# A change to a kernel

A Trainium2 kernel in Tile for eight cores. Each change is traced through the code before it is run; then its result is given, and at the end why.

## The inputs

From the reference program:

~~~python
D_MODEL = 2048
BATCH = 1
SEQ = 256
DEPTH = 2
N_A_LAYERS = DEPTH // 2
N_B_LAYERS = DEPTH - N_A_LAYERS
MLA_HEADS = 16
Q_LORA = 512
KV_LORA = 512
QK_NOPE = 128
QK_ROPE = 64
QK_HEAD = QK_NOPE + QK_ROPE
V_HEAD = 128
MLA_WIDTH = MLA_HEADS * V_HEAD
A_IN_COLS = Q_LORA + KV_LORA + QK_ROPE + MLA_WIDTH
ROPE_THETA = 10000.0
Q_BLOCK = 128
DIL_GROUPS = ((128, 1), (512, 4), (2048, 16))
N_GROUPS = 3
DIL_HEADS = 16
DIL_HEAD_DIM = 128
DIL_WIDTH = DIL_HEADS * DIL_HEAD_DIM
B_Q_COLS = N_GROUPS * DIL_WIDTH
B_IN_COLS = B_Q_COLS + DIL_WIDTH
KV_SHARED_COLS = 2 * N_GROUPS * DIL_WIDTH
LOOKBACK = 128
BAND_BLK = 128
ALIBI_MAX = 8.0
EPS = 1e-6
NEG_INF = -1e30
kernel_name = "yoco_mla_dilated_alibi_hybrid"
_drawn_inputs = setup_float32
def setup_float32(seed: int = 0) -> dict:
    key = jax.random.key(0)
    ks = jax.random.split(key, 20)
    f32 = jnp.float32
    def w(k, shape, fan_in):
        return jax.random.normal(k, shape, f32) * (fan_in ** -0.5)
    def gain(k, shape):
        return 1.0 + 0.02 * jax.random.normal(k, shape, f32)
    nA, nB = N_A_LAYERS, N_B_LAYERS
    return {
        "x": jax.random.normal(ks[0], (BATCH, SEQ, D_MODEL), f32),
        "a_ln": gain(ks[1], (nA, D_MODEL)),
        "a_w_in": w(ks[2], (nA, D_MODEL, A_IN_COLS), D_MODEL),
        "a_ln_q": gain(ks[3], (nA, Q_LORA)),
        "a_w_q_up": w(ks[4], (nA, Q_LORA, MLA_HEADS * QK_HEAD), Q_LORA),
        "a_ln_kv": gain(ks[5], (nA, KV_LORA)),
        "a_w_kv_up": w(ks[6], (nA, KV_LORA, MLA_HEADS * (QK_NOPE + V_HEAD)), KV_LORA),
        "a_q_norm": gain(ks[7], (nA, QK_HEAD)),
        "a_k_norm": gain(ks[8], (nA, QK_HEAD)),
        "a_w_o": w(ks[9], (nA, MLA_WIDTH, D_MODEL), MLA_WIDTH),
        "kv_ln": gain(ks[10], (D_MODEL,)),
        "kv_w": w(ks[11], (D_MODEL, KV_SHARED_COLS), D_MODEL),
        "kv_k_norm": gain(ks[12], (N_GROUPS, DIL_HEAD_DIM)),
        "b_ln": gain(ks[13], (nB, D_MODEL)),
        "b_w_in": w(ks[14], (nB, D_MODEL, B_IN_COLS), D_MODEL),
        "b_q_norm": gain(ks[15], (nB, N_GROUPS, DIL_HEAD_DIM)),
        "b_w_o": w(ks[16], (nB, DIL_WIDTH, D_MODEL), DIL_WIDTH),
    }
def setup_float32(seed=0):
    import zlib
    import numpy as np
    out = dict(_drawn_inputs(seed))
    spreads = {}
    factors = {'a_ln': 8.0,
     'a_ln_q': 8.0,
     'a_ln_kv': 8.0,
     'a_q_norm': 8.0,
     'a_k_norm': 8.0,
     'kv_ln': 8.0,
     'kv_k_norm': 8.0,
     'b_ln': 8.0,
     'b_q_norm': 8.0}
    for name, (base, spread) in spreads.items():
        noise = np.random.default_rng([zlib.crc32(name.encode()), seed]).standard_normal(out[name].shape)
        drawn = base * np.exp(spread * noise) if base else spread * noise
        out[name] = __import__('jax').numpy.asarray(drawn.astype(out[name].dtype))
    for name, factor in factors.items():
        out[name] = (out[name] * factor).astype(out[name].dtype)
    return out
def setup_inputs():
    return {k: jnp.asarray(v).astype(jnp.bfloat16) for k, v in setup_float32(0).items()}
~~~

## The kernel

This version passes the check below. Parts that the changes do not touch are left out, as marked.

~~~python
import math
import ml_dtypes
import numpy as np
import concourse.bass as bass
from concourse import mybir
F32 = mybir.dt.float32
F16 = mybir.dt.float16
BF = mybir.dt.bfloat16
ACT = mybir.ActivationFunctionType
ALU = mybir.AluOpType
AX = mybir.AxisListType.X
GROUPS = [list(range(8))]
EPS = 1e-6
NB = 2
KT = 16
DILS = (1, 4, 16)
NEG = -1e30
DEPTH = 4
def input_shard_spec():
    return {}
def _tables():
    p = np.arange(128)
    ident = np.eye(128, dtype=np.float32)
    half = 32
# ... lines 25 to 34 left out
    mask_a = np.where(rel >= 0, 0.0, NEG).astype(np.float32)
    slopes = 2.0 ** (-8.0 * np.arange(1, 17, dtype=np.float32) / 16.0)
    valid = [(rel >= 0) & (rel % d == 0) & (rel // d <= 128) for d in DILS]
    bias = np.empty((8, 128, 2, 3, 256), np.float32)
# ... lines 39 to 44 left out
def kernel(tc, ins, outs):
    nc = tc.nc
    out = outs[0]
    V, S, T, G = nc.vector, nc.scalar, nc.tensor, nc.gpsimd
# ... lines 49 to 53 left out
    with ExitStack() as es:
        wp = es.enter_context(tc.sbuf_pool(name="weights", bufs=1))
        ap = es.enter_context(tc.sbuf_pool(name="acts", bufs=1))
        sp = es.enter_context(tc.sbuf_pool(name="small", bufs=2))
# ... lines 58 to 60 left out
        po = es.enter_context(tc.psum_pool(name="ps_o", bufs=1))
# ... lines 62 to 65 left out
        def A(shape, dt, name):
            return ap.tile(shape, dt, name=name)
        def W(shape, name, tag=None):
            return wp.tile(shape, BF, name=name, tag=tag or name)
        def tiny(n, name, dt=F32):
            return sp.tile([128, n], dt, name=name, tag=name)
        payc = [A([128, 258], BF, f"payc{b}") for b in range(NB)]
        evc = [A([128, 8, 258], BF, f"evc{b}") for b in range(NB)]
        payo = [A([128, 2, 128], F16, f"payo{b}") for b in range(NB)]
# ... lines 75 to 81 left out
        payg = [A([128, 2, 128], F16, f"payg{b}") for b in range(NB)]
# ... lines 83 to 89 left out
        def gather(ev, pay):
            sem = next(sem_it)
            inc = cc.remote_dma_broadcast_einops(ev, pay, remote_sem=sem, repeat="R p f -> S p R f")
            cc.wait_inc(sem, inc, acquire=[ev])
# ... lines 94 to 99 left out
        mask_a = cb[:, 128:384]
        xt = ap.tile([128, NB, 2048], BF, name="xt", tag="xt")
        w_in = ins["a_w_in"][0].rearrange("(k p) c -> p k c", p=128)
        wc = W([128, KT, 128], "wc", "wc")
        wkv = W([128, 4, 512], "wkv")
# ... lines 105 to 107 left out
        def ldx(b, h):
            nc.sync.dma_start(out=xt[:, b, 1024 * h:1024 * h + 1024], in_=x_d[b * 128:(b + 1) * 128, 1024 * h:1024 * h + 1024])
# ... lines 110 to 112 left out
        def ldv(nm, row, n):
            v_d = ins[nm]
            src = v_d[:, :] if nm == "kv_k_norm" else (v_d[0] if len(v_d.shape) > 1 else v_d[:])
            if len(src.shape) == 1:
                src = src.rearrange("(k p) -> k p", p=128)
            nc.sync.dma_start(out=vec[row:row + n, :], in_=src)
# ... lines 119 to 131 left out
        def ld(dst, src):
            i = nc.sync.dma_start(out=dst, in_=src)
            if len(chain) >= DEPTH:
                tc.add_manual_dep(i.ins, chain[-DEPTH].ins.name,
                                  mybir.DependencyInfo(mybir.DependencyClass.Sync, mybir.DependencyReason.DATA))
            chain.append(i)
        wp_ = W([128, KT, 64], "wp_")
        wg = W([128, KT, 256], "wg", "wg")
# ... lines 140 to 155 left out
        sl = bass.ds(pid * 256, 256)
        def load_b(dst, src):
            for q in range(4):
                ks = slice(4 * q, 4 * q + 4)
                ld(dst[:, ks], src[:, ks])
# ... lines 161 to 172 left out
        V.tensor_copy(id32[:], idb)
        id16 = A([128, 128], F16, "id16")
        V.tensor_copy(id16[:], idb)
        id16q = A([128, 128], F16, "id16q")
        V.tensor_scalar(out=id16q[:], in0=idb, scalar1=0.25, scalar2=None, op0=ALU.mult)
        ones = A([128, 1], BF, "ones")
        V.memset(ones[:], 1.0)
# ... lines 180 to 184 left out
        def rsqrt(dst, src, bias=0.0):
            t = sp.tile([128, 8], F32, name="lnt", tag="lnt")
            n = src.shape[-1]
            S.activation(t[:, 0:n], src, ACT.Ln, bias=bias)
            S.activation(dst, t[:, 0:n], ACT.Exp, scale=-0.5)
        def silu_pre(gps, r, tag):
            nr = tiny(1, "nr")
            V.tensor_scalar(out=nr[:], in0=r, scalar1=-1.0, scalar2=None, op0=ALU.mult)
            e = sp.tile([128, 256], F32, name="sil_e", tag="sil_e", bufs=1)
            S.activation(e[:], gps, ACT.Exp, scale=nr[:])
            V.tensor_scalar(out=e[:], in0=e[:], scalar1=1.0, scalar2=1e18, op0=ALU.add, op1=ALU.min)
            S.activation(e[:], e[:], ACT.Ln)
            S.activation(e[:], e[:], ACT.Exp, scale=-1.0)
            sg = sp.tile([128, 256], F16, name="sil_g", tag="sil_g")
            V.scalar_tensor_tensor(out=sg[:], in0=gps, scalar=r, in1=e[:], op0=ALU.mult, op1=ALU.mult)
            return sg
        def silu_T(sg, dst):
            ps = pt.tile([128, 2, 128], F16, name="sil_p", tag="tp")
            for j in range(2):
                T.transpose(ps[:, j, :], sg[:, 128 * j:128 * j + 128], id16[:])
            S.copy(dst, ps[:])
        xT = ap.tile([128, KT, 256], BF, name="xT", tag="xT")
        wch = W([128, KT, 128], "wch", "wch")
        wcl = W([128, KT, 128], "wcl", "wcl")
        wph = W([128, KT, 64], "wph", "wc")
        wg16 = wg[:].bitcast(F16)
        zt = sp.tile([128, 768], F32, name="zt", tag="sbuf_s")
        zb = zt[:, 0:256].bitcast(BF)
        V.memset(zb, 0.0)
        sgA = A([128, NB, 2, 128], F16, "sgA")
        krope = A([128, NB, 64], F32, "krope")
        khi = A([128, 3, 256], BF, "khi")
        klo = A([128, 3, 256], BF, "klo")
        vA = A([128, NB, 2, 128], F16, "vA")
        xsT = A([128, 2, 256], F32, "xsT")
        e1s, rxs, ixs, spes, rxq = [], [], [], [], []
        for b in range(NB):
            e1s.append(A([128, 1], F32, f"e1_{b}"))
            rxs.append(A([128, 1], F32, f"rx_{b}"))
            ixs.append(A([128, 1], F32, f"ix_{b}"))
            rxq.append(A([128, 1], F32, f"rxq_{b}"))
            spes.append(A([128, 1], F32, f"spe_{b}"))
        def ropef(dst, src, b, nh):
            c = rope_c[b].unsqueeze(1).to_broadcast([128, nh, 64])
            s0 = rope_s[b][:, 0:32].unsqueeze(1).to_broadcast([128, nh, 32])
            s1 = rope_s[b][:, 32:64].unsqueeze(1).to_broadcast([128, nh, 32])
            t1 = sp.tile([128, 2, 64], F32, name="rp1", tag="rp1")
            t2 = sp.tile([128, 2, 64], F32, name="rp2", tag="rp2")
            V.tensor_tensor(out=t1[:, 0:nh, :], in0=src, in1=c, op=ALU.mult)
            V.tensor_tensor(out=t2[:, 0:nh, 0:32], in0=src[:, :, 32:64], in1=s0, op=ALU.mult)
            V.tensor_tensor(out=t2[:, 0:nh, 32:64], in0=src[:, :, 0:32], in1=s1, op=ALU.mult)
            V.tensor_tensor(out=dst, in0=t1[:, 0:nh, :], in1=t2[:, 0:nh, :], op=ALU.add)
        def warm(n, z):
            wz = pm.tile([128, 512], F32, name="warm", tag="mm")
            for i in range(n):
                T.matmul(wz[:], z[:, 0:128], z, start=True, stop=True)
        gst = {}
        KORD = list(range(2, KT)) + [0, 1]
        KORD2 = list(range(4, KT)) + [2, 3, 0, 1]
        def split_wc():
            for k in (0, 1):
                pr = sp.tile([128, 128], F32, name="wcp", tag="kn", bufs=2)
# ... lines 247 to 251 left out
            for k in KORD2[:-2]:
                if k > 3:
                    S.activation(wch[:, k, :], wc[:, k, :], ACT.Copy, scale=gT[:, k:k + 1])
                V.scalar_tensor_tensor(out=wcl[:, k, :], in0=wc[:, k, :], scalar=gT[:, k:k + 1],
                                       in1=wch[:, k, :], op0=ALU.mult, op1=ALU.subtract)
        def split_wp():
            prs = []
            for h in range(2):
                ks = slice(8 * h, 8 * h + 8)
                pr = sp.tile([128, 768], F32, name="wpr", tag="sbuf_s")
                pv_ = pr[:, 0:512].rearrange("p (k c) -> p k c", k=8)
                V.tensor_tensor(out=pv_, in0=wp_[:, ks, :], in1=gT[:, ks].unsqueeze(2).to_broadcast([128, 8, 64]), op=ALU.mult)
                prs.append(pv_)
            for h in range(2):
                ks = slice(8 * h, 8 * h + 8)
                S.copy(wph[:, ks, :], prs[h])
            for h in range(2):
                ks = slice(8 * h, 8 * h + 8)
                V.tensor_tensor(out=wp_[:, ks, :], in0=prs[h], in1=wph[:, ks, :], op=ALU.subtract)
        def split_wg(eng):
            for k in range(KT):
                if eng == "pool" and k % 8 >= 3:
                    G.tensor_scalar(out=wg16[:, k, :], in0=wg[:, k, :], scalar1=gT[:, k:k + 1], scalar2=1.0, op0=ALU.mult, op1=ALU.mult)
                if eng == "dve" and k % 8 < 3:
                    V.tensor_scalar(out=wg16[:, k, :], in0=wg[:, k, :], scalar1=gT[:, k:k + 1], scalar2=None, op0=ALU.mult)
        def vec_A():
            pv = po.tile([128, 16], BF, name="pvA", tag="o")
            T.transpose(pv[:], vecA[:], cb[0:16, 0:16])
            V.tensor_copy(gT[:, 0:16], pv[:])
        def vec_rest():
            pv = po.tile([128, 46], BF, name="pv", tag="o")
            T.transpose(pv[:], vec[:], cb[0:46, 0:46])
            V.tensor_copy(gT[:, 16:62], pv[:])
            nc.gpsimd.tensor_copy(lnc[:], gT[:, bass.ds(pidp + 48, 1)])
            nc.gpsimd.tensor_copy(gown[:, 0, :], gT[:, bass.ds(pidp * 2 + 16, 2)])
            nc.gpsimd.tensor_copy(gown[:, 1, :], gT[:, bass.ds(pidp * 2 + 32, 2)])
        def x_T(b, qs=range(4)):
            tk = slice(128 * b, 128 * b + 128)
            for q in qs:
                ps = pt.tile([128, 4, 128], BF, name="xps", tag="tp")
                for i in range(4):
                    k = 4 * q + i
                    T.transpose(ps[:, i, :], xt[:, b, 128 * k:128 * k + 128], idb)
                if q % 2:
                    V.tensor_copy(xT[:, 4 * q:4 * q + 4, tk], ps[:])
                else:
                    S.copy(xT[:, 4 * q:4 * q + 4, tk], ps[:])
        def a_stage1(b):
            tk = slice(128 * b, 128 * b + 128)
            cps = pm.tile([128, 128], F32, name="cps", tag="mm")
            for k in KORD:
                T.matmul(cps[:], wch[:, k, :], xT[:, k, tk], start=(k == 2), stop=False)
                T.matmul(cps[:], wcl[:, k, :], xT[:, k, tk], start=False, stop=(k == 1))
            sq = sp.tile([128, 128], BF, name="csq", tag="csq", bufs=1)
            S.activation(sq[:], cps[:], ACT.Square)
            V.tensor_scalar(out=payc[b][:, 0:128], in0=cps[:], scalar1=lnc[:], scalar2=None, op0=ALU.mult)
            V.scalar_tensor_tensor(out=payc[b][:, 128:256], in0=cps[:], scalar=lnc[:], in1=payc[b][:, 0:128],
                                   op0=ALU.mult, op1=ALU.subtract)
            gst["sq", b] = sq
        def a_stage1b(b):
            ssp = po.tile([128, 1], F32, name="ssp", tag="o")
            T.matmul(ssp[:], gst["sq", b][:], ones[:], start=True, stop=True)
            V.tensor_copy(payc[b][:, 256:257], ssp[:])
            V.tensor_tensor(out=payc[b][:, 257:258], in0=ssp[:], in1=payc[b][:, 256:257], op=ALU.subtract)
            gather(evc[b][:], payc[b][:])
        def x_stats(b):
            ssx = tiny(2, "ssx")
            for h in range(2):
                junk = sp.tile([128, 768], F32, name="xsq", tag="sbuf_s")
                S.activation(junk[:, 0:512].bitcast(BF), xt[:, b, 1024 * h:1024 * h + 1024], ACT.Square, accum_out=ssx[:, h:h + 1])
            V.tensor_tensor(out=ixs[b][:], in0=ssx[:, 0:1], in1=ssx[:, 1:2], op=ALU.add)
            V.tensor_scalar(out=ixs[b][:], in0=ixs[b][:], scalar1=1.0 / 2048, scalar2=EPS, op0=ALU.mult, op1=ALU.add)
            V.tensor_scalar(out=e1s[b][:], in0=ixs[b][:], scalar1=EPS, scalar2=None, op0=ALU.mult)
            rsqrt(rxs[b][:], ixs[b][:])
            V.tensor_scalar(out=rxq[b][:], in0=rxs[b][:], scalar1=192 ** -0.5, scalar2=None, op0=ALU.mult)
        def a_kpe(b):
            tk = slice(128 * b, 128 * b + 128)
            kps = pm.tile([128, 64], F32, name="kps", tag="mm")
            for k in range(KT):
                T.matmul(kps[:], xT[:, k, tk], wph[:, k, :], start=(k == 0), stop=False)
                T.matmul(kps[:], xT[:, k, tk], wp_[:, k, :], start=False, stop=(k == KT - 1))
            junk2 = sp.tile([128, 64], BF, name="pesq", tag="pesq", bufs=1)
            S.activation(junk2[:], kps[:], ACT.Square, scale=rxq[b][:], accum_out=spes[b][:])
            kg = sp.tile([128, 1, 64], F32, name="kg", tag="kg")
            V.scalar_tensor_tensor(out=kg[:, 0, :], in0=kps[:], scalar=rxs[b][:], in1=gB[:, 1, 128:192], op0=ALU.mult, op1=ALU.mult)
            ropef(krope[:, b:b + 1, :], kg[:], b, 1)
        def a_gate(b):
            tk = slice(128 * b, 128 * b + 128)
            gps = pm.tile([128, 256], F32, name="gps", tag="mm")
            for k in range(KT):
                T.matmul(gps[:], xT[:, k, tk], wg16[:, k, :], start=(k == 0), stop=(k == KT - 1))
            gst["gps", b] = gps
        def a_silu(b):
            gst[b] = silu_pre(gst["gps", b][:], rxs[b][:], f"A{b}")
        def a_gate_T(b):
            tk = slice(128 * b, 128 * b + 128)
            silu_T(gst[b], sgA[:, b])
            ps = pt.tile([128, 2, 128], BF, name="xsp", tag="tp")
            for j in range(2):
                T.transpose(ps[:, j, :], xs[:, b, 128 * j:128 * j + 128], idb)
            V.tensor_scalar(out=xsT[:, :, tk], in0=ps[:], scalar1=1.0 / 16, scalar2=None, op0=ALU.mult)
        def softmax(parts, n):
            ms, ss, res = [], [], []
            for ps, scale, bia in parts:
                s = sp.tile([128, 768], F32, name="sbuf_s", tag="sbuf_s")
                dst = s[:, 0:n].rearrange("p (g k) -> p g k", g=ps.shape[1]) if len(ps.shape) == 3 else s[:, 0:n]
                m = tiny(1, "mx")
                if scale is None:
                    V.tensor_tensor(out=dst, in0=ps, in1=bia, op=ALU.add)
                else:
                    V.scalar_tensor_tensor(out=dst, in0=ps, scalar=scale, in1=bia, op0=ALU.mult, op1=ALU.add)
                V.tensor_reduce(out=m[:], in_=s[:, 0:n], axis=AX, op=ALU.max, negate=True)
                ms.append(m)
                ss.append(s)
            dens = []
            for s, m in zip(ss, ms):
                den = tiny(1, "den")
                P = sp.tile([128, 768], F16, name="P", tag="P")
                S.activation(P[:, 0:n], s[:, 0:n], ACT.Exp, bias=m[:], accum_out=den[:])
                dens.append((P, den))
            for P, den in dens:
                V.reciprocal(den[:], den[:])
                dg = sp.tile([128, 128], F16, name="dg", tag="dg")
                V.tensor_scalar(out=dg[:], in0=id16[:], scalar1=den[:], scalar2=None, op0=ALU.mult)
                res.append((P, dg))
            return res
        def p_transpose(P, dg, n):
            PT = sp.tile([128, 768], F16, name="PT", tag="PT")
            nt = n // 128
            step = 3 if nt == 6 else 4
            for s0 in range(0, nt, step):
                s1 = min(nt, s0 + step)
                pp = pt.tile([128, 512], F32, name="ptp", tag="tp")
                for s in range(s0, s1):
                    T.matmul(pp[:, 128 * (s - s0):128 * (s - s0) + 128], P[:, 128 * s:128 * s + 128], dg[:],
                             start=True, stop=True)
                if s0 == 0:
                    V.tensor_copy(PT[:, 128 * s0:128 * s1], pp[:, 0:128 * (s1 - s0)])
                else:
                    S.copy(PT[:, 128 * s0:128 * s1], pp[:, 0:128 * (s1 - s0)])
            return PT
        def pv_mul(PT, n, vtile, sg, dst):
            nt = n // 128
            o = po.tile([128, 128], F32, name="ops", tag="o")
            for s in range(nt):
                T.matmul(o[:], vtile(s), PT[:, 128 * s:128 * s + 128], start=(s == 0), stop=(s == nt - 1))
            V.scalar_tensor_tensor(out=dst, in0=o[:], scalar=1.0 / 64, in1=sg, op0=ALU.mult, op1=ALU.mult)
        class A2:
            def __init__(self, b):
                self.b = b
                self.nk = 128 * (b + 1)
                self.R = tiny(8, "R")
                self.sst = tiny(4, "sst")
            def kv(self):
                b = self.b
                self.kvps = kvps = pm.tile([128, 2, 256], F32, name="kvps", tag="mm")
                for i in range(4):
                    for hl in range(2):
                        T.matmul(kvps[:], evc[b][:, 4 + i, 128 * hl:128 * hl + 128], wkv[:, i, :],
                                 start=(i == 0 and hl == 0), stop=(i == 3 and hl == 1))
            def pre(self):
                b = self.b
                red = tiny(2, "red")
                V.tensor_reduce(out=red[:], in_=evc[b][:, :, 256:258].rearrange("p (t r) o -> p t r o", t=2),
                                axis=mybir.AxisListType.XY, op=ALU.add)
                self.it = it = tiny(2, "it")
                V.tensor_scalar(out=it[:], in0=red[:], scalar1=1.0 / 512, scalar2=e1s[b][:], op0=ALU.mult, op1=ALU.add)
                self.tq = tiny(1, "tq")
                V.tensor_scalar(out=self.tq[:], in0=it[:, 0:1], scalar1=192 * EPS, scalar2=None, op0=ALU.mult)
                self.w = w = tiny(1, "w")
                V.tensor_scalar(out=w[:], in0=spes[b][:], scalar1=EPS, scalar2=it[:, 1:2], op0=ALU.add, op1=ALU.mult)
                self.rkv = rkv = tiny(1, "rkv")
                rsqrt(rkv[:], it[:, 1:2])
            def kvpost(self):
                b = self.b
                it, rkv, kvps = self.it, self.rkv, self.kvps
                R, sst = self.R, self.sst
                jq = sp.tile([128, 192], BF, name="jq", tag="jq", bufs=1)
                for j in range(2):
                    S.activation(jq[:, 0:128], kvps[:, j, 0:128], ACT.Square, scale=192 ** -0.5, accum_out=sst[:, 2 + j:3 + j])
                rsqrt(R[:, 2:4], sst[:, 2:4], self.w[:])
                self.kn = kn = sp.tile([128, 2, 128], F32, name="kn", tag="kn")
                self.kpe = kpe = sp.tile([128, 2, 64], F32, name="kpe", tag="kpe")
                V.tensor_scalar(out=R[:, 4:6], in0=R[:, 2:4], scalar1=it[:, 1:2], scalar2=rkv[:], op0=ALU.mult, op1=ALU.mult)
                for j in range(2):
                    V.scalar_tensor_tensor(out=kn[:, j, :], in0=kvps[:, j, 0:128], scalar=R[:, 2 + j:3 + j],
                                           in1=gB[:, 1, 0:128], op0=ALU.mult, op1=ALU.mult)
                for j in range(2):
                    V.tensor_scalar(out=kpe[:, j, :], in0=krope[:, b, :], scalar1=R[:, 4 + j:5 + j], scalar2=None, op0=ALU.mult)
            def vpost(self):
                S.activation(vA[:, self.b], self.kvps[:, :, 128:256], ACT.Copy, scale=self.rkv[:])
            def q(self):
                b = self.b
                self.qps = qps = pm.tile([128, 2, 192], F32, name="qps", tag="mm")
                for i in range(4):
                    for hl in range(2):
                        T.matmul(qps[:], evc[b][:, i, 128 * hl:128 * hl + 128], wq[:, i, :],
                                 start=(i == 0 and hl == 0), stop=(i == 3 and hl == 1))
            def qpost(self):
                b, qps = self.b, self.qps
                self.qg = qg = sp.tile([128, 2, 192], F32, name="qg", tag="qg", bufs=1)
                V.tensor_tensor(out=qg[:], in0=qps[:], in1=gB[:, 0, :].unsqueeze(1).to_broadcast([128, 2, 192]), op=ALU.mult)
                self.qpe = qpe = sp.tile([128, 2, 64], F32, name="qpe", tag="qpe", bufs=1)
                ropef(qpe[:], qg[:, :, 128:192], b, 2)
                jq = sp.tile([128, 192], BF, name="jq", tag="jq", bufs=1)
                for j in range(2):
                    S.activation(jq[:], qps[:, j, :], ACT.Square, accum_out=self.sst[:, j:j + 1])
                rsqrt(self.R[:, 0:2], self.sst[:, 0:2], self.tq[:])
            def tsplit(self, n0, n1, pe, hi, lo):
                ps = pt.tile([128, 3, 128], F32, name="qkp", tag="tp")
                T.transpose(ps[:, 0, :], n0, id32[:])
                T.transpose(ps[:, 1, :], n1, id32[:])
                T.transpose(ps[:, 2, :], pe[:].rearrange("p a b -> p (a b)"), id32[:])
                S.copy(hi, ps[:])
                V.tensor_tensor(out=lo, in0=ps[:], in1=hi, op=ALU.subtract)
            def tk(self):
                tk = slice(128 * self.b, 128 * self.b + 128)
                self.tsplit(self.kn[:, 0, :], self.kn[:, 1, :], self.kpe, khi[:, :, tk], klo[:, :, tk])
            def tq_(self):
                self.qhi = sp.tile([128, 3, 128], BF, name="qhi", tag="qhi", bufs=1)
                self.qlo = sp.tile([128, 3, 128], BF, name="qlo", tag="qlo", bufs=1)
                self.tsplit(self.qg[:, 0, 0:128], self.qg[:, 1, 0:128], self.qpe, self.qhi[:], self.qlo[:])
            def scores(self):
                nk, R = self.nk, self.R
                qhi, qlo = self.qhi, self.qlo
                sc2 = psc.tile([128, 2, 512], F32, name="scA", tag="sc")
                for j in range(2):
                    sc = sc2[:, j, 0:nk]
                    pairs = ((qhi, khi), (qhi, klo), (qlo, khi))
                    for n, (qa, ka) in enumerate(pairs):
                        T.matmul(sc, qa[:, j, :], ka[:, j, 0:nk], start=(n == 0), stop=False)
                    for n, (qa, ka) in enumerate(pairs):
                        ps_ = slice(64 * j, 64 * j + 64)
                        T.matmul(sc, qa[ps_, 2, :], ka[ps_, 2, 0:nk], start=False, stop=(n == 2))
                self.sc2 = sc2
            def soft(self):
                nk, R, sc2 = self.nk, self.R, self.sc2
                gst["att", self.b] = softmax([(sc2[:, j, 0:nk], R[:, j:j + 1], mask_a[:, 256 - nk:256]) for j in range(2)], nk)
        def a_stage2b(b):
            nk = 128 * (b + 1)
            res = gst["att", b]
            PTs = [p_transpose(P, dg, nk) for P, dg in res]
            for j in range(2):
                pv_mul(PTs[j], nk, lambda q, j=j: vA[:, q, j, :], sgA[:, b, j, :], payo[b][:, j, :])
            gather(evo[b][:], payo[b][:].rearrange("p a b -> p (a b)"))
        def a_stage3(b):
            tk = slice(128 * b, 128 * b + 128)
            hp = pm.tile([128, 2, 128], F32, name="hp", tag="mm")
            for cb in range(2):
                for k in range(KT):
                    T.matmul(hp[:, cb, :], wo[:, k, 128 * cb:128 * cb + 128], evo[b][:, k // 2, 128 * (k % 2):128 * (k % 2) + 128],
                             start=(k == 0), stop=(k == KT - 1))
            V.scalar_tensor_tensor(out=payh[b][:], in0=hp[:], scalar=4.0, in1=xsT[:, :, tk], op0=ALU.mult, op1=ALU.add)
            for g, ev in ((0, evk), (1, evb)):
                for cb in range(2):
                    V.tensor_scalar(out=payk[b][:, g, cb, :], in0=payh[b][:, cb, :], scalar1=gown[:, g, cb:cb + 1], scalar2=None, op0=ALU.mult)
                gather(ev[b][:], payk[b][:, g].rearrange("p a b -> p (a b)"))
            sq = sp.tile([128, 2, 128], BF, name="hsq", tag="hsq", bufs=1)
            S.activation(sq[:], payh[b][:], ACT.Square)
            ssp = po.tile([128, 1], F32, name="hss", tag="o")
            for cb in range(2):
                T.matmul(ssp[:], sq[:, cb, :], ones[:], start=(cb == 0), stop=(cb == 1))
            V.tensor_copy(pays[b][:], ssp[:])
            gather(evs[b][:], pays[b][:])
        kTb = A([128, 6, 256], F16, "kTb")
        vB = A([128, NB, 3, 2, 128], F16, "vB")
        sgB = A([128, NB, 2, 128], F16, "sgB")
        class BBlock:
            def __init__(self, b):
                self.b = b
                self.tk = slice(128 * b, 128 * b + 128)
                self.nk = 128 * (b + 1)
                self.hk = evk[b][:].rearrange("p r (c t) -> p (r c) t", c=2)
                self.hb = evb[b][:].rearrange("p r (c t) -> p (r c) t", c=2)
                mh = tiny(1, "mh")
                V.tensor_reduce(out=mh[:], in_=evs[b][:].rearrange("p r o -> p (r o)"), axis=AX, op=ALU.add)
                V.tensor_scalar(out=mh[:], in0=mh[:], scalar1=1.0 / 2048, scalar2=EPS / 256, op0=ALU.mult, op1=ALU.add)
                self.r16 = tiny(1, "r16")
                rsqrt(self.r16[:], mh[:])
                self.e2 = tiny(1, "e2")
                V.tensor_scalar(out=self.e2[:], in0=mh[:], scalar1=EPS, scalar2=None, op0=ALU.mult)
                self.e2k = tiny(1, "e2k")
                V.tensor_scalar(out=self.e2k[:], in0=mh[:], scalar1=128 * EPS, scalar2=None, op0=ALU.mult)
                self.qTb = sp.tile([128, 6, 128], F16, name="qTb", tag="qTb")
            def half(self, ps, c0, lhs, rhs):
                w = rhs(0).free_size()
                for k in range(KT):
                    T.matmul(ps[:, c0:c0 + w], lhs[:, k, :], rhs(k), start=(k == 0), stop=(k == KT - 1))
            def bank(self):
                return pm.tile([128, 512], F32, name="bps", tag="mm")
            def norm(self, ps, items):
                n = len(items)
                ss = tiny(4, "bss")
                jb = sp.tile([128, 128], BF, name="jb", tag="jb")
# ... lines 546 to 554 left out
                nrm = sp.tile([128, 512], F16, name="nrm", tag="nrm")
# ... lines 556 to 559 left out
            def norm_T(self, nrm, items):
                n = len(items)
                tp = pt.tile([128, 4, 128], F16, name="btp", tag="tp")
                for i in range(n):
                    T.transpose(tp[:, i, :], nrm[:, 128 * i:128 * i + 128], id16[:])
                for i in range(0, n, 2):
                    isq, t = items[i]
                    dst = self.qTb[:, t:t + 2, :] if isq else kTb[:, t:t + 2, self.tk]
                    gcol = (59 if isq else 56) + t // 2
                    S.activation(dst, tp[:, i:i + 2, :], ACT.Copy, scale=gT[:, gcol:gcol + 1])
            IT = ([(False, 0), (False, 1), (False, 2), (False, 3)],
                  [(False, 4), (False, 5), (True, 0), (True, 1)],
                  [(True, 2), (True, 3), (True, 4), (True, 5)])
            def m0(self):
                self.p0 = self.bank()
                self.half(self.p0, 0, self.hk, lambda k: wk[:, k, 0:2, :])
            def m1(self):
                self.p1 = self.bank()
                self.half(self.p1, 0, self.hk, lambda k: wk[:, k, 2, :])
                self.half(self.p1, 256, self.hb, lambda k: wqb[:, k, 0, :])
            def m2(self):
                self.p2 = self.bank()
                self.half(self.p2, 0, self.hb, lambda k: wqb[:, k, 1:3, :])
            def n(self, i):
                setattr(self, f"n{i}", self.norm(getattr(self, f"p{i}"), self.IT[i]))
            def t(self, i):
                self.norm_T(getattr(self, f"n{i}"), self.IT[i])
            def m3a(self):
                self.p3 = self.bank()
                self.half(self.p3, 0, self.hb, lambda k: wgb[:, k, :])
            def m3b(self):
                self.half(self.p3, 256, self.hk, lambda k: wv0[:, k, :])
            def sil(self):
                b = self.b
                self.sg = silu_pre(self.p3[:, 0:256], self.r16[:], f"B{b}")
                V.tensor_scalar(out=vB[:, b, 0], in0=self.p3[:, 256:512].rearrange("p (j d) -> p j d", j=2), scalar1=self.r16[:],
                                scalar2=None, op0=ALU.mult)
            def t3(self):
                silu_T(self.sg, sgB[:, self.b])
            def m4(self, g):
                if g == 1:
                    self.p4 = self.bank()
                self.half(self.p4, 256 * (g - 1), self.hk, lambda k: wv12[:, k, g - 1, :])
            def v4(self):
                b, p4 = self.b, self.p4
                src = p4[:].rearrange("p (g j d) -> p g j d", g=2, j=2)
                S.activation(vB[:, b, 1], src[:, 0], ACT.Copy, scale=self.r16[:])
                V.tensor_scalar(out=vB[:, b, 2], in0=src[:, 1], scalar1=self.r16[:], scalar2=None, op0=ALU.mult)
            def scores(self, j):
                nk = self.nk
                sc = psc.tile([128, 1024], F32, name="scB", tag="sc")
                for g in range(3):
                    T.matmul(sc[:, nk * g:nk * g + nk], self.qTb[:, 2 * g + j, :], kTb[:, 2 * g + j, 0:nk], start=True, stop=True)
                self.sc = (sc[:, 0:3 * nk].rearrange("p (g k) -> p g k", g=3), None, bias[:, j, :, 256 - nk:256])
            def soft(self):
                return softmax([self.sc], 3 * self.nk)[0]
            def ptr(self, pd):
                return p_transpose(pd[0], pd[1], 3 * self.nk)
            def pvm(self, PT, j):
                b, nt = self.b, self.b + 1
                pv_mul(PT, 3 * self.nk, lambda q: vB[:, q % nt, q // nt, j, :], sgB[:, b, j, :], payg[b][:, j, :])
            def send(self):
                gather(evg[self.b], payg[self.b][:].rearrange("p a b -> p (a b)"))
            def proj(self):
                b = self.b
                yp = pm.tile([128, 256], F32, name="yp", tag="mm")
                for k in range(KT):
                    T.matmul(yp[:], evg[b][:, k // 2, 128 * (k % 2):128 * (k % 2) + 128], wo2[:, k, :],
                             start=(k == 0), stop=False, skip_group_check=True)
                for cb in range(2):
                    T.matmul(yp[:, 128 * cb:128 * cb + 128], payh[b][:, cb, :], id16q[:], start=False, stop=(cb == 1),
                             skip_group_check=True)
                S.activation(payf[b][:], yp[:], ACT.Copy, scale=64.0)
                gather(evf[b], payf[b][:])
                nc.sync.dma_start(out=out[0, self.tk, :], in_=evf[b].rearrange("p r c -> p (r c)"))
        vec_A()
        warm(14, zb)
        split_wc()
        x_T(0)
        vec_rest()
        a_stage1(0)
        x_T(1, (0, 1))
        a_stage1b(0)
        x_T(1, (2, 3))
        split_wp()
        a_stage1(1)
        x_stats(0)
        a_kpe(0)
        a_stage1b(1)
        x_stats(1)
        a_kpe(1)
        split_wg("pool")
        a0, a1 = A2(0), A2(1)
        warm(4, wkv[:, 0, :])
        a0.q()
        a0.pre()
        a0.qpost()
        a0.kv()
        split_wg("dve")
        a0.kvpost()
        a0.tq_()
        a_gate(0)
        a0.tk()
        a0.vpost()
        a0.scores()
        a_silu(0)
        a0.soft()
        a1.q()
        a_gate_T(0)
        a_stage2b(0)
        a1.pre()
        a1.qpost()
        a1.kv()
        a1.kvpost()
        a1.tq_()
        a_gate(1)
        a_stage3(0)
        a1.tk()
        a1.vpost()
        a1.scores()
        a_silu(1)
        a1.soft()
        a_gate_T(1)
        a_stage2b(1)
        bias = ap.tile([128, 2, 3, 256], F32, name="bias", tag="xt")
        wgb = W([128, KT, 256], "wgb", "wg")
        load_b(wgb[:, :, :], bin_d[:, :, 3, sl])
        wv0 = ap.tile([128, KT, 256], BF, name="wv0", tag="xT")
        load_b(wv0[:, :, :], kv_d[:, :, 3, sl])
        ld(bias[:], bias_d[bass.ds(pid * 128, 128), :].rearrange("p (h g k) -> p h g k", h=2, g=3))
        wv12 = W([128, KT, 2, 256], "wv12")
        for g in range(2):
            load_b(wv12[:, :, g, :], kv_d[:, :, 4 + g, sl])
        wo2 = W([128, KT, 256], "wo2", "wo")
        load_b(wo2[:, :, :], ins["b_w_o"][0].rearrange("(k p) c -> p k c", p=128)[:, :, sl])
        B0 = BBlock(0)
        B0.m0()
        a_stage3(1)
        B0.n(0)
        B0.m1()
        B0.n(1)
        B0.t(0)
        B0.m2()
        B0.n(2)
        B0.t(1)
        B0.m3a()
        B0.t(2)
        B0.m3b()
        B0.scores(0)
        s00 = B0.soft()
        B0.sil()
        B0.m4(1)
        B0.scores(1)
        s01 = B0.soft()
        B0.m4(2)
        B0.v4()
        B1 = BBlock(1)
        B1.m0()
        B0.t3()
        PT0 = B0.ptr(s00)
        PT1 = B0.ptr(s01)
        B1.n(0)
        B1.m1()
        B0.pvm(PT0, 0)
        B0.pvm(PT1, 1)
        B0.send()
        B1.n(1)
        B1.t(0)
        B1.m2()
        B1.n(2)
        B1.t(1)
        B1.m3a()
        B1.t(2)
        B0.proj()
        B1.m3b()
        B1.scores(0)
        s10 = B1.soft()
        B1.m4(1)
        B1.scores(1)
        s11 = B1.soft()
        B1.sil()
        B1.m4(2)
        PT0 = B1.ptr(s10)
        B1.v4()
        B1.t3()
        PT1 = B1.ptr(s11)
        B1.pvm(PT0, 0)
        B1.pvm(PT1, 1)
        B1.send()
        warm(9, wo2[:, 0:2, :].rearrange("p k c -> p (k c)"))
        B1.proj()
~~~

## The check

Each version is built for the chip and then run in the instruction-level simulator with its race detector on. The run must end, and the outputs must be finite and agree with the reference within bounds. A version can fail by a data race, a semaphore race, a deadlock, NaN or inf, wrong values, a read of memory that it has not written, or a refusal by the build. The simulator fills memory that was never written with NaN and refuses most reads of bytes that still belong to an earlier tile. Tile gives a tile its slot at its first write; tiles of one tag take their slots in the order in which the code first writes them, while other ready work may be reordered; a deadlock over slots is found when the kernel is built.

## Change 1, to the kernel above

~~~diff
--- before.py
+++ after.py
@@ -187,17 +187,21 @@
             n = src.shape[-1]
             S.activation(t[:, 0:n], src, ACT.Ln, bias=bias)
             S.activation(dst, t[:, 0:n], ACT.Exp, scale=-0.5)
-        def silu_pre(gps, r, tag):
-            nr = tiny(1, "nr")
-            V.tensor_scalar(out=nr[:], in0=r, scalar1=-1.0, scalar2=None, op0=ALU.mult)
-            e = sp.tile([128, 256], F32, name="sil_e", tag="sil_e", bufs=1)
-            S.activation(e[:], gps, ACT.Exp, scale=nr[:])
-            V.tensor_scalar(out=e[:], in0=e[:], scalar1=1.0, scalar2=1e18, op0=ALU.add, op1=ALU.min)
-            S.activation(e[:], e[:], ACT.Ln)
-            S.activation(e[:], e[:], ACT.Exp, scale=-1.0)
-            sg = sp.tile([128, 256], F16, name="sil_g", tag="sil_g")
-            V.scalar_tensor_tensor(out=sg[:], in0=gps, scalar=r, in1=e[:], op0=ALU.mult, op1=ALU.mult)
-            return sg
+        class Silu:
+            def __init__(self, gps, r):
+                self.gps, self.r = gps, r
+                nr = tiny(1, "nr")
+                V.tensor_scalar(out=nr[:], in0=r, scalar1=-1.0, scalar2=None, op0=ALU.mult)
+                self.e = sp.tile([128, 256], F32, name="sil_e", tag="sil_e", bufs=1)
+                S.activation(self.e[:], gps, ACT.Exp, scale=nr[:])
+            def s2(self):
+                V.tensor_scalar(out=self.e[:], in0=self.e[:], scalar1=1.0, scalar2=1e18, op0=ALU.add, op1=ALU.min)
+            def s3(self):
+                S.activation(self.e[:], self.e[:], ACT.Ln)
+                S.activation(self.e[:], self.e[:], ACT.Exp, scale=-1.0)
+            def s4(self):
+                self.sg = sp.tile([128, 256], F16, name="sil_g", tag="sil_g")
+                V.scalar_tensor_tensor(out=self.sg[:], in0=self.gps, scalar=self.r, in1=self.e[:], op0=ALU.mult, op1=ALU.mult)
         def silu_T(sg, dst):
             ps = pt.tile([128, 2, 128], F16, name="sil_p", tag="tp")
             for j in range(2):
@@ -262,6 +266,7 @@
                 pv_ = pr[:, 0:512].rearrange("p (k c) -> p k c", k=8)
                 V.tensor_tensor(out=pv_, in0=wp_[:, ks, :], in1=gT[:, ks].unsqueeze(2).to_broadcast([128, 8, 64]), op=ALU.mult)
                 prs.append(pv_)
+            x_stats(0)
             for h in range(2):
                 ks = slice(8 * h, 8 * h + 8)
                 S.copy(wph[:, ks, :], prs[h])
@@ -270,9 +275,9 @@
                 V.tensor_tensor(out=wp_[:, ks, :], in0=prs[h], in1=wph[:, ks, :], op=ALU.subtract)
         def split_wg(eng):
             for k in range(KT):
-                if eng == "pool" and k % 8 >= 3:
+                if eng == "pool" and k % 8 >= 5:
                     G.tensor_scalar(out=wg16[:, k, :], in0=wg[:, k, :], scalar1=gT[:, k:k + 1], scalar2=1.0, op0=ALU.mult, op1=ALU.mult)
-                if eng == "dve" and k % 8 < 3:
+                if eng == "dve" and k % 8 < 5:
                     V.tensor_scalar(out=wg16[:, k, :], in0=wg[:, k, :], scalar1=gT[:, k:k + 1], scalar2=None, op0=ALU.mult)
         def vec_A():
             pv = po.tile([128, 16], BF, name="pvA", tag="o")
@@ -342,39 +347,43 @@
                 T.matmul(gps[:], xT[:, k, tk], wg16[:, k, :], start=(k == 0), stop=(k == KT - 1))
             gst["gps", b] = gps
         def a_silu(b):
-            gst[b] = silu_pre(gst["gps", b][:], rxs[b][:], f"A{b}")
-        def a_gate_T(b):
+            return Silu(gst["gps", b][:], rxs[b][:])
+        def a_gate_T(b, sil):
             tk = slice(128 * b, 128 * b + 128)
-            silu_T(gst[b], sgA[:, b])
+            silu_T(sil.sg, sgA[:, b])
             ps = pt.tile([128, 2, 128], BF, name="xsp", tag="tp")
             for j in range(2):
                 T.transpose(ps[:, j, :], xs[:, b, 128 * j:128 * j + 128], idb)
             V.tensor_scalar(out=xsT[:, :, tk], in0=ps[:], scalar1=1.0 / 16, scalar2=None, op0=ALU.mult)
-        def softmax(parts, n):
-            ms, ss, res = [], [], []
-            for ps, scale, bia in parts:
-                s = sp.tile([128, 768], F32, name="sbuf_s", tag="sbuf_s")
-                dst = s[:, 0:n].rearrange("p (g k) -> p g k", g=ps.shape[1]) if len(ps.shape) == 3 else s[:, 0:n]
-                m = tiny(1, "mx")
-                if scale is None:
-                    V.tensor_tensor(out=dst, in0=ps, in1=bia, op=ALU.add)
-                else:
-                    V.scalar_tensor_tensor(out=dst, in0=ps, scalar=scale, in1=bia, op0=ALU.mult, op1=ALU.add)
-                V.tensor_reduce(out=m[:], in_=s[:, 0:n], axis=AX, op=ALU.max, negate=True)
-                ms.append(m)
-                ss.append(s)
-            dens = []
-            for s, m in zip(ss, ms):
-                den = tiny(1, "den")
-                P = sp.tile([128, 768], F16, name="P", tag="P")
-                S.activation(P[:, 0:n], s[:, 0:n], ACT.Exp, bias=m[:], accum_out=den[:])
-                dens.append((P, den))
-            for P, den in dens:
-                V.reciprocal(den[:], den[:])
-                dg = sp.tile([128, 128], F16, name="dg", tag="dg")
-                V.tensor_scalar(out=dg[:], in0=id16[:], scalar1=den[:], scalar2=None, op0=ALU.mult)
-                res.append((P, dg))
-            return res
+        class Soft:
+            def __init__(self, parts, n):
+                self.n, self.ms, self.ss, self.dens = n, [], [], []
+                for ps, scale, bia in parts:
+                    s = sp.tile([128, 768], F32, name="sbuf_s", tag="sbuf_s")
+                    dst = s[:, 0:n].rearrange("p (g k) -> p g k", g=ps.shape[1]) if len(ps.shape) == 3 else s[:, 0:n]
+                    m = tiny(1, "mx")
+                    if scale is None:
+                        V.tensor_tensor(out=dst, in0=ps, in1=bia, op=ALU.add)
+                    else:
+                        V.scalar_tensor_tensor(out=dst, in0=ps, scalar=scale, in1=bia, op0=ALU.mult, op1=ALU.add)
+                    V.tensor_reduce(out=m[:], in_=s[:, 0:n], axis=AX, op=ALU.max, negate=True)
+                    self.ms.append(m)
+                    self.ss.append(s)
+            def exp(self):
+                n = self.n
+                for s, m in zip(self.ss, self.ms):
+                    den = tiny(1, "den")
+                    P = sp.tile([128, 768], F16, name="P", tag="P")
+                    S.activation(P[:, 0:n], s[:, 0:n], ACT.Exp, bias=m[:], accum_out=den[:])
+                    self.dens.append((P, den))
+            def fin(self):
+                self.res = []
+                for P, den in self.dens:
+                    V.reciprocal(den[:], den[:])
+                    dg = sp.tile([128, 128], F16, name="dg", tag="dg")
+                    V.tensor_scalar(out=dg[:], in0=id16[:], scalar1=den[:], scalar2=None, op0=ALU.mult)
+                    self.res.append((P, dg))
+                return self.res
         def p_transpose(P, dg, n):
             PT = sp.tile([128, 768], F16, name="PT", tag="PT")
             nt = n // 128
@@ -390,11 +399,12 @@
                 else:
                     S.copy(PT[:, 128 * s0:128 * s1], pp[:, 0:128 * (s1 - s0)])
             return PT
-        def pv_mul(PT, n, vtile, sg, dst):
+        def pv_mul(PTs, n, vtile, sg, dst):
             nt = n // 128
-            o = po.tile([128, 128], F32, name="ops", tag="o")
-            for s in range(nt):
-                T.matmul(o[:], vtile(s), PT[:, 128 * s:128 * s + 128], start=(s == 0), stop=(s == nt - 1))
+            o = po.tile([128, 2, 128], F32, name="ops", tag="o")
+            for j in range(2):
+                for s in range(nt):
+                    T.matmul(o[:, j, :], vtile(s, j), PTs[j][:, 128 * s:128 * s + 128], start=(s == 0), stop=(s == nt - 1))
             V.scalar_tensor_tensor(out=dst, in0=o[:], scalar=1.0 / 64, in1=sg, op0=ALU.mult, op1=ALU.mult)
         class A2:
             def __init__(self, b):
@@ -486,13 +496,11 @@
                 self.sc2 = sc2
             def soft(self):
                 nk, R, sc2 = self.nk, self.R, self.sc2
-                gst["att", self.b] = softmax([(sc2[:, j, 0:nk], R[:, j:j + 1], mask_a[:, 256 - nk:256]) for j in range(2)], nk)
-        def a_stage2b(b):
+                return Soft([(sc2[:, j, 0:nk], R[:, j:j + 1], mask_a[:, 256 - nk:256]) for j in range(2)], nk)
+        def a_stage2b(b, so):
             nk = 128 * (b + 1)
-            res = gst["att", b]
-            PTs = [p_transpose(P, dg, nk) for P, dg in res]
-            for j in range(2):
-                pv_mul(PTs[j], nk, lambda q, j=j: vA[:, q, j, :], sgA[:, b, j, :], payo[b][:, j, :])
+            PTs = [p_transpose(P, dg, nk) for P, dg in so.res]
+            pv_mul(PTs, nk, lambda q, j: vA[:, q, j, :], sgA[:, b], payo[b][:])
             gather(evo[b][:], payo[b][:].rearrange("p a b -> p (a b)"))
         def a_stage3(b):
             tk = slice(128 * b, 128 * b + 128)
@@ -591,20 +599,22 @@
                 self.half(self.p3, 256, self.hk, lambda k: wv0[:, k, :])
             def sil(self):
                 b = self.b
-                self.sg = silu_pre(self.p3[:, 0:256], self.r16[:], f"B{b}")
-                V.tensor_scalar(out=vB[:, b, 0], in0=self.p3[:, 256:512].rearrange("p (j d) -> p j d", j=2), scalar1=self.r16[:],
+                self.si = Silu(self.p3[:, 0:256], self.r16[:])
+            def t3(self):
+                silu_T(self.si.sg, sgB[:, self.b])
+            def m4(self, g):
+                self.p4 = self.bank()
+                self.half(self.p4, 0, self.hk, lambda k: wv12[:, k, g - 1, :])
+            def v4(self, g):
+                b = self.b
+                src = self.p4[:, 0:256].rearrange("p (j d) -> p j d", j=2)
+                if g == 1:
+                    S.activation(vB[:, b, g], src, ACT.Copy, scale=self.r16[:])
+                else:
+                    V.tensor_scalar(out=vB[:, b, g], in0=src, scalar1=self.r16[:], scalar2=None, op0=ALU.mult)
+            def v0(self):
+                V.tensor_scalar(out=vB[:, self.b, 0], in0=self.p3[:, 256:512].rearrange("p (j d) -> p j d", j=2), scalar1=self.r16[:],
                                 scalar2=None, op0=ALU.mult)
-            def t3(self):
-                silu_T(self.sg, sgB[:, self.b])
-            def m4(self, g):
-                if g == 1:
-                    self.p4 = self.bank()
-                self.half(self.p4, 256 * (g - 1), self.hk, lambda k: wv12[:, k, g - 1, :])
-            def v4(self):
-                b, p4 = self.b, self.p4
-                src = p4[:].rearrange("p (g j d) -> p g j d", g=2, j=2)
-                S.activation(vB[:, b, 1], src[:, 0], ACT.Copy, scale=self.r16[:])
-                V.tensor_scalar(out=vB[:, b, 2], in0=src[:, 1], scalar1=self.r16[:], scalar2=None, op0=ALU.mult)
             def scores(self, j):
                 nk = self.nk
                 sc = psc.tile([128, 1024], F32, name="scB", tag="sc")
@@ -612,12 +622,12 @@
                     T.matmul(sc[:, nk * g:nk * g + nk], self.qTb[:, 2 * g + j, :], kTb[:, 2 * g + j, 0:nk], start=True, stop=True)
                 self.sc = (sc[:, 0:3 * nk].rearrange("p (g k) -> p g k", g=3), None, bias[:, j, :, 256 - nk:256])
             def soft(self):
-                return softmax([self.sc], 3 * self.nk)[0]
-            def ptr(self, pd):
-                return p_transpose(pd[0], pd[1], 3 * self.nk)
-            def pvm(self, PT, j):
+                return Soft([self.sc], 3 * self.nk)
+            def ptr(self, so):
+                return p_transpose(so.res[0][0], so.res[0][1], 3 * self.nk)
+            def pvm(self, PTs):
                 b, nt = self.b, self.b + 1
-                pv_mul(PT, 3 * self.nk, lambda q: vB[:, q % nt, q // nt, j, :], sgB[:, b, j, :], payg[b][:, j, :])
+                pv_mul(PTs, 3 * self.nk, lambda q, j: vB[:, q % nt, q // nt, j, :], sgB[:, b], payg[b][:])
             def send(self):
                 gather(evg[self.b], payg[self.b][:].rearrange("p a b -> p (a b)"))
             def proj(self):
@@ -643,44 +653,50 @@
         x_T(1, (2, 3))
         split_wp()
         a_stage1(1)
-        x_stats(0)
+        a0, a1 = A2(0), A2(1)
+        a0.q()
+        a_stage1b(1)
         a_kpe(0)
-        a_stage1b(1)
-        x_stats(1)
-        a_kpe(1)
-        split_wg("pool")
-        a0, a1 = A2(0), A2(1)
-        warm(4, wkv[:, 0, :])
-        a0.q()
         a0.pre()
         a0.qpost()
+        split_wg("pool")
         a0.kv()
         split_wg("dve")
         a0.kvpost()
         a0.tq_()
         a_gate(0)
+        si0 = a_silu(0)
+        si0.s2()
         a0.tk()
+        si0.s3()
+        si0.s4()
+        a0.scores()
+        x_stats(1)
+        a_kpe(1)
         a0.vpost()
-        a0.scores()
-        a_silu(0)
-        a0.soft()
+        so0 = a0.soft()
+        so0.exp()
         a1.q()
-        a_gate_T(0)
-        a_stage2b(0)
+        a_gate_T(0, si0)
+        so0.fin()
+        a_stage2b(0, so0)
         a1.pre()
         a1.qpost()
         a1.kv()
         a1.kvpost()
         a1.tq_()
+        a_stage3(0)
         a_gate(1)
-        a_stage3(0)
+        si1 = a_silu(1)
+        si1.s2()
         a1.tk()
+        si1.s3()
+        si1.s4()
+        a1.scores()
         a1.vpost()
-        a1.scores()
-        a_silu(1)
-        a1.soft()
-        a_gate_T(1)
-        a_stage2b(1)
+        so1 = a1.soft()
+        so1.exp()
+        so1.fin()
         bias = ap.tile([128, 2, 3, 256], F32, name="bias", tag="xt")
         wgb = W([128, KT, 256], "wgb", "wg")
         load_b(wgb[:, :, :], bin_d[:, :, 3, sl])
@@ -694,25 +710,36 @@
         load_b(wo2[:, :, :], ins["b_w_o"][0].rearrange("(k p) c -> p k c", p=128)[:, :, sl])
         B0 = BBlock(0)
         B0.m0()
-        a_stage3(1)
+        a_gate_T(1, si1)
+        a_stage2b(1, so1)
         B0.n(0)
         B0.m1()
+        a_stage3(1)
         B0.n(1)
         B0.t(0)
         B0.m2()
         B0.n(2)
         B0.t(1)
         B0.m3a()
+        B0.m3b()
         B0.t(2)
-        B0.m3b()
+        B0.sil()
+        B0.si.s2()
+        B0.si.s3()
+        B0.si.s4()
+        B0.v0()
+        B0.m4(1)
         B0.scores(0)
         s00 = B0.soft()
-        B0.sil()
-        B0.m4(1)
+        s00.exp()
+        B0.v4(1)
+        B0.m4(2)
         B0.scores(1)
         s01 = B0.soft()
-        B0.m4(2)
-        B0.v4()
+        s00.fin()
+        s01.exp()
+        B0.v4(2)
+        s01.fin()
         B1 = BBlock(1)
         B1.m0()
         B0.t3()
@@ -720,8 +747,7 @@
         PT1 = B0.ptr(s01)
         B1.n(0)
         B1.m1()
-        B0.pvm(PT0, 0)
-        B0.pvm(PT1, 1)
+        B0.pvm([PT0, PT1])
         B0.send()
         B1.n(1)
         B1.t(0)
@@ -731,20 +757,28 @@
         B1.m3a()
         B1.t(2)
         B0.proj()
-        B1.m3b()
         B1.scores(0)
         s10 = B1.soft()
-        B1.m4(1)
+        s10.exp()
+        B1.m3b()
+        B1.sil()
+        B1.si.s2()
+        B1.si.s3()
+        B1.si.s4()
+        B1.v0()
+        s10.fin()
         B1.scores(1)
         s11 = B1.soft()
-        B1.sil()
+        s11.exp()
+        B1.m4(1)
+        B1.v4(1)
+        PT0 = B1.ptr(s10)
+        B1.t3()
+        s11.fin()
         B1.m4(2)
-        PT0 = B1.ptr(s10)
-        B1.v4()
-        B1.t3()
+        B1.v4(2)
         PT1 = B1.ptr(s11)
-        B1.pvm(PT0, 0)
-        B1.pvm(PT1, 1)
+        B1.pvm([PT0, PT1])
         B1.send()
-        warm(9, wo2[:, 0:2, :].rearrange("p k c -> p (k c)"))
+        warm(7, wo2[:, 0:2, :].rearrange("p k c -> p (k c)"))
         B1.proj()
~~~

### Trace

**1. Hunks in diff order.**
- `silu_pre` becomes class `Silu`: steps `__init__`, `s2`, `s3`, `s4`; tags "nr", "sil_e" (bufs=1), "sil_g".
- `split_wp` calls `x_stats(0)` between the products and `S.copy(wph...)`; tag "sbuf_s".
- `split_wg`: the Pool/DVE split moves from 3 to 5 of each 8 k.
- `a_silu` returns the object; `a_gate_T` takes it.
- `softmax` becomes `Soft` with `exp` and `fin`; tags "sbuf_s", "mx", "den", "P", "dg".
- `pv_mul` takes both PTs and uses one `[128, 2, 128]` F32 "o" tile.
- `a_stage2b`, `ptr` and `pvm` follow those signatures.
- `m4(g)` takes a bank per g; `v4(g)` and `v0` are separate.
- The main sequence is reordered; `warm(4, ...)` goes; the final warm is 7.

**2. Silu.** For si0, `a_silu(0)` writes `e` from `gst["gps", 0]`, which `a_gate(0)` set on the line before. Then come `s2`, `s3` (after `a0.tk`), `s4`. `s4` reads gps, r and e and sets `sg`; `a_gate_T(0, si0)` follows it. si1: `s4` precedes `a_gate_T(1, si1)`. B0 and B1: `s4` precedes `t3`. Only one `e` is live at a time: the next `Silu` is constructed after the former `s4`. `rxs[0]` is written in `x_stats(0)` and `rxs[1]` in `x_stats(1)`, both earlier than their `Silu`. The arithmetic is the old arithmetic.

**3. x_stats inside split_wp.** `sp` has bufs=2. The "sbuf_s" order is zt, prs[0], prs[1], junk h=0, junk h=1. zt's last read is in `warm(14, zb)`, so both slots then go to prs. Question: does junk h=0 wait for ever? Its first write, `S.activation(junk[:, 0:512]...)`, needs prs[0] released. That release needs `S.copy(wph[:, ks, :], prs[h])` and `V.tensor_tensor(out=wp_[:, ks, :], in0=prs[h], ...)`, both written later in the code, the first on the same engine. Neither reads ixs, e1s, rxs or rxq, so neither depends on the junk tile. wph takes the "wc" slot, whose printed readers are all in `split_wc`. The copies are therefore ready while the activation is not, and ready work may be taken ahead of it. The sequence becomes copy, subtract, release, junk. There is no cycle in the graph. A strictly code-ordered ScalarE queue would deadlock, but the stated ordering binds only first writes within one tag, and the copies write wph, another tag.

`x_stats` is defined after `split_wp`, but the call happens later, so the name is bound. It runs once for b=0, because the top-level call is removed. It reads only `xt[:, 0]`.

**4. split_wg.** Pool takes k=5,6,7,13,14,15; DVE takes k=0..4 and 8..12. Each k is covered exactly once. In-place conversion of a k row touches only that row, as both dtypes are two bytes. Both calls precede `a_gate(0)`. Operands are SBUF, which GpSimd can access.

**5. pv_mul.** Tile "o" is 2 × 128 × 4 = 1024 bytes, within one 2 KiB bank. j=0 runs its whole group, then j=1 issues start=True. The Trainium skill's PSUM page says the first matmul clears written-bits over the whole bank but not the data. Could j=1's start fall amid j=0's chain if PT1 is ready first? Both groups write the same bank from TensorE, and same-bank TensorE pairs keep queue order. With j=0 finished, no later matmul accumulates into its half, so the sums stay.

The evacuation is `[128,2,128]` for o, for `sgA[:, b]` or `sgB[:, b]`, and for `payo[b][:]` or `payg[b][:]`; only o is in PSUM. For A with b=0, nt=1 and the only s is 0; with b=1, s is 0 and 1, reading `vA[:, s, j]`. For B with b=1, nt in `pvm` is 2: s=0 gives vB[:,0,0], s=3 gives vB[:,1,1], s=5 gives vB[:,1,2]. The lambdas accept `(q, j)`. PT needs two slots at once and has two.

**6. Soft.** so0: `soft`, `exp`, `fin`, then `a_stage2b(0, so0)` reads `res`. so1: `fin` precedes `a_stage2b(1, so1)`. s00: `exp`, later `fin`, then `ptr(s00)`. s01: `exp`, `fin`, `ptr(s01)`. s10: `fin` precedes `ptr(s10)`; s11: `fin` precedes `ptr(s11)`. "P", "den" and "dg" never need three live tiles at once: B0 has two P, and B1's first exp waits on B0's `ptr`, written earlier. `self.sc` is consumed by the constructor before `scores(1)` rebinds it.

**7. m4, v4, v0.** In both blocks `m4(1)` is followed by `v4(1)` before `m4(2)` rebinds `self.p4`. `m4(g)` fills columns 0..255, and `v4` reads exactly these. `v0` reads `p3[:, 256:512]` after `m3b`. vB groups 0, 1 and 2 of each b are all written before that block's `pvm`. Every element of vB is covered.

**8. New A order.** `a0.q()` reads evc[0] after `a_stage1b(0)` gathered it, and it only writes qps. `a0.pre` needs `spes[0]` (from `a_kpe(0)`, just before) and `e1s[0]` (from `x_stats(0)`). `a0.qpost` needs tq, set in `pre`. `a0.kvpost` needs `krope[:, 0]`, set in `a_kpe(0)`. `a1.pre` needs `e1s[1]` and `spes[1]`; `x_stats(1)` and `a_kpe(1)` precede it. `a_stage3(0)` needs xsT block 0 (`a_gate_T(0, si0)`) and evo[0]; both are earlier. `a_stage3(1)` follows `a_gate_T(1, si1)` and `a_stage2b(1, so1)`. Every producer precedes its consumer.

**9. "mm" slots.** The count of `pm` is left out. First writes run cps1, qps0, kps0, kvps0, gps0, kps1, qps1, kvps1, hp0, gps1, p0, p1, hp1, p2, p3. Could a holder's release depend on a later tile? qps0's readers in `qpost` are the qg product and the Squares; they use no tq. gps0's last reader is si0's `s4`, which needs nothing from kps1. kvps0 ends at `a0.vpost`, written after `a_kpe(1)`, yet vpost needs only rkv and kvps0. kvps1 ends at `a1.vpost`, free of hp0 and gps1. p0 ends at `B0.n(0)`, free of hp1. `norm` is partly left out, but it is called with the same tiles. Filling p3 across `proj` was already split, and `m3b` needs no yp. No cycle appears at any count.

**10. "o" and shared weight tags.** "o" runs ops, hss, ops, hss, ops, ops; each is released by its own evacuation. wo2 takes wo's tag, its load written before `a_stage3(1)`, the last reader. That load is last in the `ld` chain, and hp1 needs nothing after it, so the wait ends. bias (tag "xt") comes after `x_stats(1)`, wv0 (tag "xT") after `a_gate(1)`, and wgb (tag "wg") after the same call.

**11. Gathers.** The call order stays evc0, evc1, evo0, evk0/evb0/evs0, evo1, evk1/evb1/evs1, evg0, evf0, evg1, evf1, so `next(sem_it)` pairs as before. Each payload is separate per b. Whether evg and evf alias something is left out; evc[1] is still read in code before `a_stage3(0)` sends, and evo[1] before `B0.send()`.

**12. Warm removals.** `warm(4, wkv...)` and two of nine final matmuls write only a discarded bank. No reader of that bank goes with them.

**13. Weighing.** No wrong index, missing producer or cyclic wait was found. The riskiest new access is the junk tile first written in `split_wp` while both "sbuf_s" slots are held by prs. It closes by `S.copy(wph[:, ks, :], prs[h])`, which depends on nothing in `x_stats` and may go first. If anything fails, a slot deadlock at build there is the likeliest. The forecast is a pass.

Verdict before the run: it passes the check (chance of passing: 73 in 100).

### Result

The version deadlocked.

~~~text
concourse.bass_interp.DeadlockException: Deadlock detected!
Tile xsq_415 (needed by I-416, InstActivation from kernel.py::326) is waiting for a slot of tag 'sbuf_s' of pool 'small' (bufs=2); all of that tag's slots are held by wpr_410, wpr_412.
Tile wgb_928 (needed by I-929, InstDMACopy from kernel.py::133) is waiting for a slot of tag 'wg' of pool 'weights' (bufs=1); all of that tag's slots are held by wg_176.
If the tiles on a line above must be live at the same time, raise bufs= for their tag or give some of them another tag.
Core 0, ins I-418, InstActivation from kernel.py::326 deadlocked waiting for instruction I-416, InstActivation from kernel.py::326 to start in instruction I-418
Core 0, ins I-419, InstTensorTensor from kernel.py::327 deadlocked waiting for instruction I-416, InstActivation from kernel.py::326 to complete in instruction I-419
Core 0, ins I-419, InstTensorTensor from kernel.py::327 deadlocked waiting for instruction I-418, InstActivation from kernel.py::326 to complete in instruction I-419
Core 0, ins I-420, InstTensorScalarPtr from kernel.py::328 deadlocked waiting for instruction I-419, InstTensorTensor from kernel.py::327 to complete in instruction I-420
Core 0, ins I-421, InstTensorScalarPtr from kernel.py::329 deadlocked waiting for instruction I-420, InstTensorScalarPtr from kernel.py::328 to complete in instruction I-421
Core 0, ins I-423, InstActivation from kernel.py::188 deadlocked waiting for instruction I-420, InstTensorScalarPtr from kernel.py::328 to complete in instruction I-423
Core 0, ins I-423, InstActivation from kernel.py::188 deadlocked waiting for instruction I-418, InstActivation from kernel.py::326 to start in instruction I-423
Core 0, ins I-424, InstActivation from kernel.py::189 deadlocked waiting for instruction I-423, InstActivation from kernel.py::188 to complete in instruction I-424
[cut]
~~~

## Trying a fix

Step 3 sees the wait but wrongly lets the copies pass. The message has `xsq_415`, first written by I-416, waiting for 'sbuf_s' (bufs=2), held by `wpr_410` and `wpr_412`, the two `pr` tiles. I-418 is the second Square, I-419 the `ixs` add. The added `x_stats(0)` puts all three before the `S.copy` and subtract loops that read `prs`. In code order on their engines, the copies stand behind I-416 and the subtracts behind I-419, so neither slot is freed. The `wgb_928` line most likely only follows: the gates that free `wg_176` come later. A repair can put the last reads of `prs` before the first junk write. Moving the call past the copies alone leaves the subtracts behind I-419, so it goes to the end of `split_wp`, where no extra space is needed.

~~~diff
--- before.py
+++ after.py
@@ -267,5 +267,4 @@
                 V.tensor_tensor(out=pv_, in0=wp_[:, ks, :], in1=gT[:, ks].unsqueeze(2).to_broadcast([128, 8, 64]), op=ALU.mult)
                 prs.append(pv_)
-            x_stats(0)
             for h in range(2):
                 ks = slice(8 * h, 8 * h + 8)
@@ -274,4 +273,5 @@
                 ks = slice(8 * h, 8 * h + 8)
                 V.tensor_tensor(out=wp_[:, ks, :], in0=prs[h], in1=wph[:, ks, :], op=ALU.subtract)
+            x_stats(0)
         def split_wg(eng):
             for k in range(KT):
~~~

Both subtracts now precede the junk tiles, so each 'sbuf_s' slot is freed by earlier code. `x_stats(0)` still runs before `a_stage1(1)`, and before `a_kpe(0)`, which reads `rxq[0]`. No space is added. Recounted in code order, "mm" holds at most two live tiles, and "P", "dg" and "PT" at most two each. Left-out buffers that share bytes could still hide a second fault, but a pass is likely. Chance of passing: 86 in 100.

The patched version passed the check.

The run confirms that `x_stats(0)` at the end of `split_wp` ends the deadlock, and that no second fault was hidden behind it; the patched version was not run on a chip. The cycle itself is gone. Given up is the place between products and copies, while the call still precedes `a_stage1(1)`. Calling `x_stats(0)` before the products would also, by code order, put its releases first, but that is untested.

## Why change 1 failed

The first write of a tile that waits for a slot must not hold up the reads that free the slot, neither on its own engine's queue nor on another engine's through an instruction that waits for it. The in-order rule is read from the message: I-423, the Ln of `rsqrt`, waits for I-418 "to start", although its data comes through I-420. Before the change `x_stats(0)` followed `a_stage1(1)`, so both subtracts of `split_wp` were already written.

On a chip. The build stops while the instructions are being ordered, so no program exists and nothing reaches a chip.

The trace in hindsight. Step 3 went wrong. It found the slots, the holders and the later releases, and even wrote "A strictly code-ordered ScalarE queue would deadlock". It then closed on "ready work may be taken ahead of it", assuming without a check that a ready copy would overtake a blocked Square on the same engine. Permission to reorder gives no promise that a blocked instruction will be passed, so the step could not call the cycle absent.

Step 13 named this junk tile as the riskiest access and a slot deadlock as the likeliest failure, but closed it by the same assumption. Step 9 leaned on it too: it let `a0.vpost` release kvps0 because it "needs only rkv and kvps0", and concluded "No cycle appears at any count". With a single "mm" slot and ScalarE in code order, gps0 would wait for `a0.vpost`, which stands behind the Exp of si0 that reads gps0, so "at any count" does not hold. The patched version passed with that order unchanged, so the count in use has no such cycle.

To carry over. When a call that takes a tile of some tag is moved to a place where earlier tiles hold every slot of that tag, check whether the last readers that would free a slot come later in code on an engine whose queue the call's own instructions hold up while they wait for the new tile. If they do, do not count on them being scheduled ahead of it.
